# A change to a kernel

A Trainium2 kernel in Tile. Each change is traced through the code before it is run; then its result is given, and at the end why.

## The inputs

From the reference program:

~~~python
D_MODEL = 1024
BATCH = 1
SEQ = 512
DEPTH = 2
DEC_BATCH = 8
DEC_SEQ = 8
PAST_LEN = 4096
PAGE_SIZE = 128
N_BRANCH = 4
CHUNK = 64
NORM_EPS = 1e-6
MIN_FORGET = 1e-30
HG_H = 4
HG_DK = 64
HG_DV = 64
HG_W = HG_H * HG_DV
GLA_H = 4
GLA_DK = 32
GLA_DV = 64
GLA_RANK = 16
GLA_TAU = 16.0
GLA_W = GLA_H * GLA_DV
RW_H = 4
RW_N = 64
RW_W = RW_H * RW_N
RW_DECAY_RANK = 64
RW_A_RANK = 64
RW_G_RANK = 128
RW_COLS = 3 * RW_W + RW_DECAY_RANK + RW_A_RANK + RW_G_RANK
RW_LN_EPS = 64e-5
RET_H = 4
RET_DK = 64
RET_DV = 64
RET_W = RET_H * RET_DV
ROPE_BASE = 10000.0
BRANCH_W = HG_W
D_FF = 256 * (-(-(8 * D_MODEL) // (3 * 256)))
IN_WIDTHS = (HG_H * HG_DK, HG_H * HG_DK, HG_W, HG_W,
             GLA_H * GLA_DK, GLA_H * GLA_DK, GLA_W, GLA_RANK, GLA_W,
             RW_COLS,
             RET_H * RET_DK, RET_H * RET_DK, RET_W, RET_W,
             N_BRANCH * D_MODEL)
N_IN = sum(IN_WIDTHS)
RW_WIDTHS = (RW_W, RW_DECAY_RANK, RW_W, RW_W, RW_A_RANK, RW_G_RANK)
~~~

The reference program's inputs, by name, type and shape:

~~~text
x_prompt: float32 [1, 512, 1024]
x_sample: float32 [8, 8, 1024]
state_hgrn: float32 [2, 8, 4, 64, 64]
state_gla: float32 [2, 8, 4, 32, 64]
state_rwkv: float32 [2, 8, 4, 64, 64]
state_rwkv_shift: float32 [2, 8, 1024]
state_ret: float32 [2, 8, 4, 64, 64]
attn_norm_w: float32 [2, 1024]
w_in: float32 [2, 1024, 7952]
hg_lb_logits: float32 [2, 256]
hg_norm_w: float32 [2, 64]
gla_wa2: float32 [2, 16, 128]
gla_ba: float32 [2, 128]
gla_norm_w: float32 [2, 64]
rw_mu: float32 [2, 1024]
rw_w0: float32 [2, 256]
rw_w2: float32 [2, 64, 256]
rw_a0: float32 [2, 256]
rw_a2: float32 [2, 64, 256]
rw_g2: float32 [2, 128, 256]
rw_kk: float32 [2, 256]
rw_ka: float32 [2, 256]
rw_rk: float32 [2, 256]
rw_ln_w: float32 [2, 256]
rw_ln_b: float32 [2, 256]
w_branch: float32 [2, 4, 256, 1024]
w_out: float32 [2, 1024, 1024]
ffn_norm_w: float32 [2, 1024]
w_ffn_in: float32 [2, 1024, 5632]
w_ffn_out: float32 [2, 2816, 1024]
final_norm_w: float32 [1024]
~~~

## The kernel

This version passes the check below. Parts that the changes do not touch are left out, as marked.

~~~python
import math
from contextlib import ExitStack
import numpy as np
import concourse.bass as bass
import concourse.tile as tile
from concourse import mybir
from concourse.masks import make_identity
F32 = mybir.dt.float32
F16 = mybir.dt.float16
I32 = mybir.dt.int32
AF = mybir.ActivationFunctionType
ALU = mybir.AluOpType
PSUM = bass.MemoryType.PSUM
ADD, SUB, MUL, MAX, MIN = ALU.add, ALU.subtract, ALU.mult, ALU.max, ALU.min
D = 1024
SEQ = 512
NS = 64
T = SEQ + NS
HW = T // 2
DEPTH = 2
DFF = 2816
KT = D // 128
WS = 256.0
HS = 64.0
AS = 16.0
PH = 1.0 / (WS * HS)
PA = 1.0 / (WS * AS)
RMS_EPS = 1e-6
LN_EPS = 64e-5
RWC = math.exp(-0.5)
C_RW = 64
C_GL = 128
GLA_TAU = 16.0
GW = 576
RINGS = {"u": 23, "e": 6, "gs": 6, "gt": 8, "gq": 5, "gd": 4, "rd": 2, "rs": 6, "r2": 4, "r1": 3, "rk": 2, "rq": 6, "w": 4}
SIZE = {"u": 2304, "e": 1152, "gs": 2304, "gt": 1152, "gq": 512, "gd": 4608, "rd": 4608, "rs": 2304, "r2": 2304, "w": 2304,
        "r1": 1024, "rk": 1536, "rq": 512}
PS = {"b": 4, "g": 2, "r": 2}
PACE = {"rw": ("rw", "g3", "g3", 140), "hg": ("hg", "g0", "g0", 64), "gl": ("gl", "rt", "g1", 64),
        "rt": ("rt", "g2", "g2", 30)}
COL_HG, COL_GLA, COL_RW, COL_RET, COL_GATE = 0, 1024, 1808, 2832, 3856
PARAMS = [("attn_norm_w", 8), ("ffn_norm_w", 8), ("rw_w0", 2), ("rw_a0", 2), ("rw_kk", 2), ("rw_ka", 2),
          ("rw_rk", 2), ("rw_ln_w", 2), ("rw_ln_b", 2), ("hg_lb_logits", 2), ("gla_ba", 1),
          ("hg_norm_w", 1), ("gla_norm_w", 1)]
PBASE = {}
# ... lines 46 to 49 left out
PFIN = _r
NPAR = _r + 8
CF = {}
CI = {}
def host_constants():
    f = []
    pos = 0
    def put(name, a):
        nonlocal pos
        a = np.asarray(a, np.float32).reshape(128, -1)
        CF[name] = (pos, a.shape[1])
        pos += a.shape[1]
        f.append(a)
# ... lines 63 to 66 left out
    same = (h2[:, None] == h2[None, :]).astype(np.float32)
# ... lines 68 to 76 left out
    put("rw_mp", np.tile(np.concatenate([tri_s, tri_i], 1), (2, 1)))
    put("rw_ms", np.tile(np.concatenate([tri_s * blk, tri_i * blk], 1), (2, 1)))
# ... lines 79 to 93 left out
    put("scan64", np.tile((t % C_RW != 0).astype(np.float32), (128, 1)))
    put("scan8", np.tile((t[:64] % 8 != 0).astype(np.float32), (128, 1)))
# ... lines 96 to 103 left out
    posv = np.concatenate([np.arange(SEQ), 4096 + np.tile(np.arange(8), 8)]).astype(np.float32)
    ang = (posv[:, None] * inv[None, :]).astype(np.float32).astype(np.float64)
    cos, sin = np.cos(ang).T, np.sin(ang).T
    inchunk = np.concatenate([np.arange(SEQ) % C_GL, np.tile(np.arange(8), 8)])
# ... lines 108 to 127 left out
LEVELS = (64, 32, 16, 8, 4, 2, 1)
def run(steps):
    for _ in steps:
        pass
def result(steps):
    while True:
        try:
            next(steps)
        except StopIteration as e:
            return e.value
def together(a, b):
    res = [None, None]
    live = [a, b]
# ... lines 141 to 150 left out
class Net:
    def __init__(self, ctx, tc, t):
        self.tc, self.nc, self.io = tc, tc.nc, t
        nc = self.nc
        def pool(name, bufs, **k):
            return ctx.enter_context(tc.tile_pool(name=name, bufs=bufs, **k))
        self.cp = pool("const", 1)
        self.wp = pool("wraw", 4)
        self.gp = pool("misc", 1)
        self.dr = pool("dram", 2, space=bass.MemoryType.DRAM)
        self.rings = {n: pool("ring_" + n, b) for n, b in RINGS.items()}
        self.pss = {n: pool("ps_" + n, b, space=PSUM) for n, b in PS.items()}
    def t(self, ring, shape, name, dt=F32):
        assert int(np.prod(shape[1:])) * (2 if dt == F16 else 4) <= SIZE[ring], (shape, name)
        return self.rings[ring].tile(list(shape), dt, tag=ring, name=name)
    def psum(self, ring, shape, name):
        return self.pss[ring].tile(list(shape), F32, tag="p" + ring, name=name)
    def cf(self, name):
        o, n = CF[name]
        return self.cst[:, o:o + n]
    def par(self, name, l, i):
        b, n = PBASE[name]
        c = b + l * n + i
        return self.pc[:, c:c + 1]
    def wload(self, pieces, nk, ncols, rings=("w",)):
        nc = self.nc
        step = GW // ncols
        tiles, parts = [], []
        for g, k0 in enumerate(range(0, nk, step)):
            kn = min(step, nk - k0)
            n = kn * ncols
            raw = self.wp.tile([128, GW], F32, tag="raw", name="raw")
# ... lines 183 to 196 left out
    def gemm(self, ps, w, ks, c0, m, rhs, step=4):
        nc = self.nc
        for i, k in enumerate(ks):
            if i and i % step == 0:
                yield
            hi, lo = rhs(k)
            wh, wl = (a[:, c0:c0 + m] for a in w(k))
            nc.tensor.matmul(ps, wh, hi, start=i == 0, stop=False)
            nc.tensor.matmul(ps, wh, lo, start=False, stop=False)
            nc.tensor.matmul(ps, wl, hi, start=False, stop=i == len(ks) - 1)
    def split(self, out_hi, out_lo, src, scale=1.0):
        nc = self.nc
        nc.scalar.activation(out_hi, src, AF.Copy, scale=scale)
        if scale == 1.0:
            nc.vector.tensor_tensor(out_lo, src, out_hi, op=SUB)
        else:
            nc.vector.scalar_tensor_tensor(out_lo, src, scale, out_hi, op0=MUL, op1=SUB)
    def setup_x(self):
# ... lines 215 to 217 left out
        self.cst = cp.tile([128, ncf], F32, name="cst")
        self.pc = cp.tile([128, NPAR], F32, name="pc")
        self.eps = cp.tile([128, 2], F32, name="eps")
        self.xd = self.dr.tile([KT, 128, T], F32, name="xd")
# ... lines 222 to 229 left out
        def load(c):
            xt.append([self.t(("gs", "rs")[c // 3], [128, 512], "xin") for _ in range(2)])
            for q, a in enumerate(xt[c]):
                cs = slice(512 * q, 512 * q + 512)
                n = 96 if c < 5 else SEQ - 480
                nc.sync.dma_start(out=a[:n], in_=t["x_prompt"][0, 96 * c:96 * c + n, cs])
                if c == 5:
                    nc.sync.dma_start(out=a[n:96], in_=xs[:, cs])
# ... lines 238 to 246 left out
        def then():
            for c in range(3, 6):
                load(c)
            self.first_norm(0)
            for c in range(3, 6):
                self.squares(c)
        self.xss = []
        return self.mix_units(0, then)
    def squares(self, c):
        if c % 3 == 0:
            self.xss.append(self.t("rq", [128, 3, 2], "xss")[:96])
        for q, a in enumerate(self.xt[c]):
            sq = self.t("e", [128, 512], "xsq", F16)[:96]
            self.nc.scalar.activation(sq, a[:96], AF.Square, accum_out=self.xss[c // 3][:, c % 3, q:q + 1])
# ... lines 261 to 285 left out
    def setup(self):
        nc, t, cp = self.nc, self.io, self.cp
        rows = self.wp.tile([128, GW], F32, tag="raw", name="prow")[:, :128]
# ... lines 289 to 296 left out
        self.lev = cp.tile([128, 7, 64], I32, name="lev")
        self.smu = cp.tile([128, KT, 18], F32, name="smu")
# ... lines 299 to 328 left out
        self.nka = cp.tile([128, 4], F32, name="nka")
# ... lines 330 to 332 left out
        sm = cp.tile([128, 8, 2], F32, name="lbs")
# ... lines 334 to 341 left out
        self.lb = cp.tile([128, 2, 2, 2], F32, name="lb")
# ... lines 343 to 346 left out
        self.qt = [cp.tile([128, 4, 64], F32, name=f"qt{i}") for i in range(3)]
        self.qg = [cp.tile([128, 4, 64], F32, name=f"qg{i}") for i in range(3)]
        self.qm = [cp.tile([128, 4, 128], F32, name=f"qm{i}") for i in range(2)]
        self.sc = [cp.tile([128, 4, 128], F32, name=f"sc{i}") for i in range(2)]
        self.scs = cp.tile([64, 4, 64], F32, name="scs")
        self.vz = [cp.tile([128, 2, 256], F32, name=f"vz{i}") for i in range(2)]
        self.kvb = [cp.tile([128, 2, 128], F32, name=f"kvb{i}") for i in range(2)]
        self.abk = [cp.tile([128, 128], F32, name=f"abk{i}") for i in range(2)]
        self.ab = cp.tile([128, 9, 2, 64], F32, name="rw_ab")
        self.ub = cp.tile([128, 9, 2, 64], F32, name="rw_ub")
        self.bb = [cp.tile([128, 2, 64], F32, name=f"rw_bb{i}") for i in range(2)]
        self.xb = cp.tile([128, 2, 64], F32, name="rw_xb")
        self.qb = [cp.tile([128, 2, 128], F32, name=f"rt_qb{i}") for i in range(2)]
        self.nkv = 0
        for a in [*self.kvb, *self.abk, self.ab, self.ub, *self.bb, self.xb, *self.qb, *self.qt, *self.qm,
                  *self.sc, self.scs, *self.vz]:
            nc.gpsimd.memset(a, 0.0)
        self.nq = self.nqg = self.nsc = self.nvz = 0
    def chunk_sums(self, out, x, mask):
        for t0 in range(0, T, 128):
            a = self.cf(mask) if t0 < SEQ else self.cf("scan8")
            ts = slice(t0, t0 + a.shape[1])
            self.nc.vector.tensor_tensor_scan(out[:, ts], a, x[:, ts], 0.0, op0=MUL, op1=ADD)
    def sq_acc(self, k, half, last=False):
        nc = self.nc
        hs = slice(half * HW, half * HW + HW)
        sq = self.t("e" if k else "rk", [128, HW], "sq")
        nc.scalar.activation(sq, self.x[k][:, hs], AF.Square)
        self.last = sq
        if k == 0:
            self.acc[half] = sq
        elif not last:
            nc.vector.tensor_tensor(self.acc[half], self.acc[half], sq, op=ADD)
    def rstd(self, half):
        nc = self.nc
        ps = self.psum("g", [128, HW], "rps")
        nc.tensor.matmul(ps, self.cf("ones"), self.acc[half], start=True, stop=True)
        r = self.t("e", [128, HW], "rstd")
        nc.scalar.activation(r, ps, AF.Ln, scale=1.0 / D, bias=self.eps[:, 0:1])
        nc.scalar.activation(r, r, AF.Exp, scale=-0.5)
        return r
    def norm_half(self, name, l, half, keep=False):
        nc = self.nc
        hs = slice(half * HW, half * HW + HW)
        if half == 0:
            self.h = [self.t("u", [128, 2, T], f"h{k}", F16) for k in range(KT)]
        self.norm_tiles(name, l, half, self.rstd(half), [x[:, hs] for x in self.x], keep)
    def norm_tiles(self, name, l, half, r, x, keep):
        nc = self.nc
        hs = slice(half * HW, half * HW + HW)
        for k in range(KT):
            o = x[k] if keep else self.t("e", [128, HW], "nrm")
            hi, lo = self.h[k][:, 0, hs], self.h[k][:, 1, hs]
            nc.vector.scalar_tensor_tensor(o, x[k], self.par(name, l, k), r, op0=MUL, op1=MUL)
            nc.scalar.copy(hi, o)
            (nc.gpsimd if k % 3 == 2 or l == half == 0 and k % 2 else nc.vector).tensor_tensor(lo, o, hi, op=SUB)
    def hl_rhs(self, tiles, half):
        hs = slice(half * HW, half * HW + HW)
        return lambda k: (tiles[k][:, 0, hs], tiles[k][:, 1, hs])
    def proj(self, w, c0, m, evac):
        for half in range(2):
            ps = self.psum("b", [128, HW], "pb")
            yield from self.gemm(ps[:m], w, range(KT), c0, m, self.hl_rhs(self.h, half))
            evac(ps[:m], half)
            yield
    def w_in(self, l, pieces, n):
        return self.wload([(self.io["w_in"][l][:, c:c + w], o, w) for c, o, w in pieces], KT, n, self.rings_in)
    def copy_evac(self, dst, scale):
        nc = self.nc
        def f(ps, half):
            nc.scalar.activation(dst[:, half * HW:half * HW + HW], ps, AF.Copy, scale=scale)
        return f
    def silu_evac(self, dst, scale):
        nc = self.nc
        def f(ps, half):
            hs = slice(half * HW, half * HW + HW)
            th = self.t("e", [128, HW], "th")
            pc = self.t("e", [128, HW], "pcp")
            nc.scalar.activation(th, ps, AF.Tanh, scale=0.5 * PH)
            nc.scalar.activation(pc, ps, AF.Copy, scale=0.5 * PH * scale)
            nc.vector.scalar_tensor_tensor(dst[:, hs], th, 1.0, pc, op0=ADD, op1=MUL)
        return f
# ... lines 429 to 448 left out
    def load_sst(self, name, l, j):
        src = self.io[name][l].rearrange("b h k v -> h k b v")
        out = []
        for b0 in (0, 4):
            s = self.t("rs", [128, 4, 128], "sstb")
            self.nc.gpsimd.memset(s, 0.0)
            for q in range(2):
                r = slice(64 * q, 64 * q + 64)
                self.nc.sync.dma_start(out=s[r, :, r], in_=src[2 * j + q][:, b0:b0 + 4])
            out.append(s)
        return out
    def load_states(self, name, l, j=None):
        src = self.io[name][l]
        src = src.rearrange("b h k v -> (h k) b v") if j is None else src.rearrange("b (j h) k v -> j (h k) b v", j=2)[j]
        s = self.t("gs", [128, 8, 64], "sst")
        self.nc.sync.dma_start(out=s, in_=src)
        return s
    def store_state64(self, name, l, j, s):
        dst = self.io[name][l].rearrange("b h k v -> h k b v")
        for q in range(2):
            self.nc.sync.dma_start(out=dst[2 * j + q], in_=s[64 * q:64 * q + 64])
    def rw_units(self, l):
        nc = self.nc
        b = COL_RW
        self.rw = rw = {n: [None, None] for n in "RKVG"}
        rw["sh"] = sh = self.gp.tile([128, KT, 9], F32, tag="rsh", name="rsh", bufs=1)
        def unit(name, i, k, pieces):
            def f():
                w = self.w_in(l, pieces, 128)
                yield
                dst = self.t("u", [128, T], "rw_" + name.lower())
                cur = self.t("u", [128, T], "cur")
                yield from self.proj(w, 0, 128, self.copy_evac(cur, PH))
                rw[name][i] = dst
                cs = cur[:, SEQ:].rearrange("p (b i) -> p b i", b=8)
                nc.gpsimd.tensor_copy(sh[:, k, 0:1], cur[:, 511:512])
                nc.gpsimd.tensor_copy(sh[:, k, 1:9], cs[:, :, 7])
                ds_ = dst[:, SEQ:].rearrange("p (b i) -> p b i", b=8)
                nc.gpsimd.tensor_scalar(dst[:, 0:1], cur[:, 0:1], -1.0, None, op0=MUL)
                nc.gpsimd.tensor_tensor(ds_[:, :, 0], self.smu[:, k, 8 * l:8 * l + 8], cs[:, :, 0], op=SUB)
                nc.gpsimd.tensor_tensor(ds_[:, :, 1:], cs[:, :, :7], cs[:, :, 1:], op=SUB)
                nc.vector.tensor_tensor(dst[:, 1:SEQ], cur[:, 0:SEQ - 1], cur[:, 1:SEQ], op=SUB)
                mu = self.smu[:, k, 16 + l:17 + l]
                nc.vector.scalar_tensor_tensor(dst, dst, mu, cur, op0=MUL, op1=ADD)
                if name == "G":
                    if i == 0:
                        nc.scalar.activation(dst[0:64], dst[0:64], AF.Tanh)
                    else:
                        nc.scalar.activation(dst, dst, AF.Tanh, scale=0.5)
                        nc.scalar.activation(dst, dst, AF.Copy, scale=0.5, bias=0.5)
            return f
        return [unit("G", 0, 2, [(b + 256, 0, 64), (b + 832, 64, 64)]), unit("G", 1, 7, [(b + 896, 0, 128)]),
                unit("K", 0, 3, [(b + 320, 0, 128)]), unit("R", 0, 0, [(b, 0, 128)]),
                unit("V", 0, 5, [(b + 576, 0, 128)]),
                unit("K", 1, 4, [(b + 448, 0, 128)]), unit("R", 1, 1, [(b + 128, 0, 128)]),
                unit("V", 1, 6, [(b + 704, 0, 128)])]
    def rw_shift_out(self, l):
        nc, t = self.nc, self.io
        ps = self.psum("r", [128, 128], "shp")
        nc.tensor.transpose(ps[:72, :], self.rw["sh"].rearrange("p k n -> p (k n)"), self.ident)
        so = self.t("rq", [128, 128], "rsho")[:72]
        nc.scalar.copy(so, ps[:72, :])
        for k in range(KT):
            for dst, src, n in RW_TILES[k]:
                nc.sync.dma_start(out=t["prompt_rwkv_shift"][l][:, src:src + n], in_=so[9 * k:9 * k + 1, dst:dst + n])
                nc.sync.dma_start(out=t["sample_rwkv_shift"][l][:, src:src + n],
                                  in_=so[9 * k + 1:9 * k + 9, dst:dst + n])
    def rw_lora(self, l):
        nc, t = self.nc, self.io
        lw = self.gp.tile([128, 3, 256], F32, tag="rlw", name="rlw", bufs=1)
        nc.gpsimd.memset(lw[64:128, 0], 0.0)
        nc.gpsimd.memset(lw[0:64, 1], 0.0)
        nc.sync.dma_start(out=lw[0:64, 0], in_=t["rw_w2"][l])
        nc.sync.dma_start(out=lw[64:128, 1], in_=t["rw_a2"][l])
        nc.sync.dma_start(out=lw[:, 2], in_=t["rw_g2"][l])
        return lw
    def rw_lora_pair(self, l, j, lw, q, name):
        nc = self.nc
        G = self.rw["G"]
# ... lines 528 to 540 left out
    def rw_gen(self, l):
        nc = self.nc
        rw = self.rw
        lw = self.rw_lora(l)
        out = self.bo["rw"] = [None, None]
        for j in range(2):
            while rw["V"][j] is None:
                yield
            O, BN = yield from self.rwkv_pair(l, j, lw)
# ... lines 550 to 562 left out
            GO = self.rw_lora_pair(l, j, lw, 2, "rw_g")
# ... lines 564 to 571 left out
    def rwkv_pair(self, l, j, lw):
        nc = self.nc
        R, K, V = (self.rw[n][j] for n in "RKV")
        halves = [slice(0, HW), slice(HW, T)]
        def tmp(name):
            return self.t("rs", [128, T], name)
        def c9(a):
            return a.rearrange("p (c s) -> p c s", c=9)
        SG = self.rw_lora_pair(l, j, lw, 0, "rw_sg")
        yield
        A = self.rw_lora_pair(l, j, lw, 1, "rw_a")
# ... lines 583 to 590 left out
        be = sq
        nc.scalar.activation(be, K, AF.Copy, scale=self.par("rw_kk", l, j))
        nc.scalar.activation(rn, rn, AF.Ln)
        nc.scalar.activation(rn, rn, AF.Exp, scale=-0.5)
        B = tmp("rb")
        self.chunk_sums(B, SG, "scan64")
        yield
        nc.vector.tensor_tensor(be, be, rn, op=MUL)
# ... lines 599 to 609 left out
        BR = self.t("rd", [128, 9, 2, 64], "rw_br")
# ... lines 611 to 614 left out
        nc.vector.tensor_tensor(al, A, be, op=MUL)
        AB = self.ab
# ... lines 617 to 620 left out
        U = self.ub
        AR = tmp("rw_ar")
# ... lines 623 to 641 left out
        BN = tmp("rw_bn")
# ... lines 643 to 651 left out
        W = yield from inverse
        O = tmp("rw_o")
        S = None
        ahead = yield from self.rw_chunk(0, AB, BR, kp, V, O)
        sst = None
        for c in range(9):
# ... lines 658 to 662 left out
            else:
                S = yield from step
# ... lines 665 to 719 left out
        at, kt, vt = (tk[:, q] for q in range(3))
# ... lines 721 to 781 left out
    def rwkv_inverse(self, U):
# ... lines 783 to 785 left out
        W = self.t("rd", [128, 9, 128], "rw_w")
# ... lines 787 to 789 left out
        d1 = self.dr.tile([8, 9, 16, 16], F32, tag="d1", name="rw_d1")
        d2 = self.dr.tile([8, 9, 16, 16], F32, tag="d2", name="rw_d2")
# ... lines 792 to 814 left out
        def part(c0, m):
            mu = self.t("r2", [128, n, 128], "imu")
            nc.vector.tensor_tensor(mu, ub[:, c0:c0 + n], self.cf(f"rw_l{m}")[:, None, :].to_broadcast([128, n, 128]),
                                    op=MUL)
            return mu
# ... lines 820 to 850 left out
    def gla_core(self, l, q, k, v, lg, nt, load, result):
# ... lines 852 to 854 left out
        B = lg
# ... lines 856 to 872 left out
        O = [self.t("gs", [128, T], "gl_o") for _ in range(2)]
        vw = 256 // nt
        S = None
        for c in range(5):
# ... lines 877 to 906 left out
            QH = self.t("gt", [128, nt, n], "gl_qh")
            KH = self.t("gt", [128, nt, n], "gl_kh")
# ... lines 909 to 925 left out
            yield
            vz, kh, vs = self.tokens(v, [KH[:, j] for j in range(nt)], ts, n)
            yield
            ops = self.psum("g", [128, 2, 128], "gop")
            for j in range(2):
                for h in range(2):
                    nc.tensor.matmul(ops[:, j, :n], vz[:n, j, 128 * h:128 * h + 128], sc[:n, 2 * j + h, :n],
                                     start=h == 0, stop=h == 1 and (S is None or samp))
                if S is not None and not samp:
# ... lines 935 to 938 left out
            if not samp:
                kv = self.psum("g", [128, nt, vw], "gkv")
                S2 = self.t("gt", [128, nt, vw], "gs")
                for j in range(nt):
                    rhs = vz[:, j] if nt == 2 else vz.rearrange("p j a -> p (j a)")
                    rhs = rhs.rearrange("p (g a b) -> p g a b", a=4, b=64)[:, :, 0::3]
                    nc.tensor.matmul(kv[:, j], kh[:, j], rhs, start=True, stop=True)
                bm = self.cf("head") if nt == 2 else self.cf("gla_head")
                nc.vector.tensor_tensor(S2, kv, bm[:, None, :].to_broadcast([128, nt, vw]), op=MUL)
                if S is not None:
                    for j in range(nt):
                        nc.vector.scalar_tensor_tensor(S2[:, j], S[:, j], eb[:, j, 0:1], S2[:, j],
                                                       op0=MUL, op1=ADD)
                S = S2
            yield
        for j in range(nt):
            self.sample_out(O[j:j + hpt // 2], sst, qz[:, hpt * j:hpt * j + hpt])
            so = self.t("gs", [128, 8, 64], "gl_sos")
            nc.gpsimd.tensor_tensor(so, sst, eb[:, j, :, None].to_broadcast([128, 8, 64]), op=MUL)
            yield
            nc.vector.tensor_tensor(so, so, self.sample_kv(kh, vs, range(j, j + hpt // 2)), op=ADD)
            yield
            if nt == 2:
                self.store_state64("sample_hgrn", l, j, so)
                if j == 0:
                    sst = load(1)
        if nt == 1:
            nc.sync.dma_start(out=self.io["sample_gla"][l].rearrange("b h k v -> (h k) b v"), in_=so)
        for j in range(2):
            nc.vector.tensor_tensor(O[j][:, 0:SEQ:128], O[j][:, 0:SEQ:128], dv[:, j, 0:4], op=ADD)
            nc.vector.tensor_tensor(O[j][:, SEQ:T:8], O[j][:, SEQ:T:8], dv[:, j, 4:12], op=ADD)
        result += [O, S]
        yield
    def gla_level(self, q, qm, k, B, nt, ts, n, m):
        nc = self.nc
        hpt = 4 // nt
        dk = 128 // hpt
        nb = n // (2 * m)
        E = self.t("gt", [128, nt, n], f"le{nt}")
        kt = self.t("gt", [128, nt, n], f"lk{nt}")
        bb, ee = (a.rearrange("p j (b w) -> p j b w", w=2 * m) for a in (B[:, :, ts], E))
        nc.vector.tensor_tensor(ee, bb, bb[:, :, :, m:m + 1].to_broadcast([128, nt, nb, 2 * m]), op=SUB)
        for u, sign in ((0, -1.0), (1, 1.0)):
            e = ee[:, :, :, m * u:m * u + m]
            nc.scalar.activation(e, e, AF.Exp, scale=sign)
        (nc.vector if nt == 2 else nc.gpsimd).tensor_tensor(kt, k[:, :, ts], E, op=MUL)
        qt = self.padded(nt)
        if nt == 1:
            qq = qm.rearrange("p h (b u i) -> p h b u i", u=2, i=m)[:, :, :, 1]
            nc.vector.tensor_tensor(qt[:, :, :n // 2].rearrange("p h (b i) -> p h b i", i=m), qq,
                                    ee[:, :, :, m:].to_broadcast([128, 4, nb, m]), op=MUL)
            return kt, qt
        for h in range(hpt):
            r = slice(dk * h, dk * h + dk)
            qq = q[r, :, ts].rearrange("p j (b u i) -> p j b u i", u=2, i=m)[:, :, :, 1]
            qo = qt[r, h::hpt, :n // 2].rearrange("p j (b i) -> p j b i", i=m)
            nc.vector.tensor_tensor(qo, qq, ee[r, :, :, m:], op=MUL)
        return kt, qt
    def padded(self, nt):
        if nt == 2:
            self.nq += 1
            return self.qt[self.nq % 3]
        self.nqg += 1
        return self.qg[self.nqg % 3]
    def gla_pred(self, sc, ps, li, m, n):
        so = sc[:n, :, :n].rearrange("p h (b u i) -> p h b u i", u=2, i=m)[:, :, :, 1]
        mk = self.lev[:n, li, None, :n // 2].to_broadcast([n, 4, n // 2])
        self.nc.vector.copy_predicated(so, mk.rearrange("p h (b i) -> p h b i", i=m),
                                       ps[:n, :, :n // 2].rearrange("p h (b i) -> p h b i", i=m))
    def tokens(self, v, kx, ts, n):
        nc = self.nc
        nt = len(kx)
        vz = self.vz[self.nvz % 2]
        self.nvz += 1
        tps = self.psum("g", [128, 4, 128], "gtp")
        for j in range(2):
            nc.tensor.transpose(tps[:n, j], v[j][:, ts], self.ident)
        for j in range(nt):
            nc.tensor.transpose(tps[:n, 2 + j], kx[j], self.ident)
        for h in range(2):
            nc.vector.tensor_copy(vz[:n, :, 192 * h:192 * h + 64], tps[:n, 0:2, 64 * h:64 * h + 64])
        if n == 128:
            kh = self.t("gt", [128, nt, 128], "gkh")
            nc.scalar.copy(kh, tps[:, 2:2 + nt])
            return vz, kh, None
        kh = self.t("gt", [128, 2, 128], "gkh")
        vs = self.t("gq", [128, 2, 64], "gvs")
        nc.gpsimd.memset(kh, 0.0)
        for h in range(2):
            r = slice(64 * h, 64 * h + 64)
            nc.scalar.copy(vs[r], tps[:n, 0:2, r])
            if nt == 2:
                nc.scalar.copy(kh[r, :, r], tps[:n, 2:4, r])
            else:
                for j in range(2):
                    q = slice(64 * j + 32 * h, 64 * j + 32 * h + 32)
                    nc.scalar.copy(kh[r, j, q], tps[:n, 2, q])
        return vz, kh, vs
    def sample_out(self, O, sst, qz):
        nc = self.nc
        nh = 2 * len(O)
        sps = self.psum("g", [128, 4, nh, 16], "gsp")
        for p in range(4):
            nc.tensor.matmul(sps[:, p], sst[:, 2 * p:2 * p + 2].rearrange("p b v -> p (b v)"), qz[:, :, 16 * p:16 * p + 16],
                             start=True, stop=True)
        for h in range(nh):
            r = slice(64 * (h % 2), 64 * (h % 2) + 64)
            o = O[h // 2][r, SEQ:].rearrange("p (q b i) -> p q b i", b=2, i=8)
            for b in range(2):
                nc.vector.tensor_tensor(o[:, :, b], o[:, :, b], sps[64 * b:64 * b + 64, :, h, 8 * b:8 * b + 8], op=ADD)
    def sample_kv(self, kh, vs, pairs):
        nc = self.nc
        kv = self.psum("g", [128, 8, 64], "gk8")
        for i, j in enumerate(pairs):
            ve = self.t("gs", [128, 8, 64], "gve")
            nc.vector.tensor_tensor(ve, vs[:, j, None].to_broadcast([128, 8, 64]),
                                    self.cf("bmask")[:, :, None].to_broadcast([128, 8, 64]), op=MUL)
            nc.tensor.matmul(kv, kh[:, j], ve, start=i == 0, stop=i == len(pairs) - 1)
        return kv
    def hg_units(self, l):
        nc = self.nc
        b = COL_HG
        hg = self.hg = {}
        def make(name, i, evac, first=None, after=None):
            def f():
                c = b + {"q": 0, "f": 256, "v": 512, "g": 768}[name] + 128 * i
                w = self.w_in(l, [(c, 0, 128)], 128)
                yield
                if first:
                    first()
                yield from self.proj(w, 0, 128, evac(i))
                if after:
                    after(i)
            return f
        def alloc():
            hg["f"], hg["k"], hg["q"] = (self.t("gd", [128, 2, T], "hg_" + n) for n in "fkq")
        def sig(i):
            def f(ps, half):
                nc.scalar.activation(hg["f"][:, i, half * HW:half * HW + HW], ps, AF.Exp, scale=-PH)
            return f
        def forget(i):
            F, K = hg["f"][:, i], hg["k"][:, i]
            nc.scalar.activation(F, F, AF.Copy, bias=1.0)
            nc.vector.reciprocal(F, F)
            nc.scalar.activation(F, F, AF.Identity, scale=self.lb[:, l, 1, i:i + 1], bias=self.lb[:, l, 0, i:i + 1])
            nc.scalar.activation(K, F, AF.Copy, scale=-1.0, bias=1.0)
            L2.append(self.t("u", [128, T], "hg_l2"))
            nc.vector.tensor_scalar(L2[i], F, 1e-30, 2.0 ** -63, op0=MAX, op1=MIN)
            nc.vector.tensor_scalar(F, F, 2.0 ** -63, None, op0=MAX)
        def logs(i):
            forget(i)
            F = [hg["f"][:, j] for j in range(2)]
            for j in range(2):
                nc.scalar.activation(L2[j], L2[j], AF.Ln, scale=2.0 ** 63)
                nc.scalar.activation(F[j], F[j], AF.Ln)
            for j in range(2):
                nc.vector.scalar_tensor_tensor(F[j], L2[j], 0.0, F[j], op0=MIN, op1=ADD)
        L2 = []
        def tile_of(name):
            def f():
                hg.setdefault(name, []).append(self.t("u", [128, T], "hg_" + name))
            return f
        def done(i):
            hg["ready"] = i + 1
        return [make("f", 0, sig, alloc, forget), make("f", 1, sig, None, logs),
                make("q", 0, lambda i: self.silu_evac(hg["q"][:, i], 1.0)),
                make("q", 1, lambda i: self.silu_evac(hg["q"][:, i], 1.0)),
                *(make("v", i, lambda i: self.copy_evac(hg["v"][i], PH), tile_of("v")) for i in range(2)),
                *(make("g", i, lambda i: self.silu_evac(hg["g"][i], AS), tile_of("g"), done) for i in range(2))]
    def hg_gen(self, l):
        hg = self.hg
        res = []
        yield from self.gla_core(l, hg["q"], hg["k"], hg["v"], hg["f"], 2,
                                 lambda j: self.load_states("state_hgrn", l, j), res)
        O, S = res
        self.store_prompt64("prompt_hgrn", l, S)
        while hg.get("ready", 0) < 2:
            yield
        yield from self.head_rms_out(O, hg["g"], self.par("hg_norm_w", l, 0), "hg")
    def store_prompt64(self, name, l, S):
        for j in range(2):
            sp = self.t("gq", [128, 1, 64], "sop")
            for h in range(2):
                r = slice(64 * h, 64 * h + 64)
                self.nc.gpsimd.tensor_copy(sp[r, 0], S[r, j, r])
            self.store_state64(name, l, j, sp)
    def gl_units(self, l):
        nc, t = self.nc, self.io
        b = COL_GLA
        gl = self.gl = {}
        def u_a():
            w = self.w_in(l, [(b + 512, 0, 144)], 144)
            wa = self.t("e", [128, 128], "gwa")[:16]
            nc.sync.dma_start(out=wa, in_=t["gla_wa2"][l])
            yield
            a = self.t("u", [128, T], "ga")[:16]
            yield from self.proj(w, 0, 16, self.copy_evac(a, PH))
            gl["g"] = [self.t("u", [128, T], "gl_g")]
            yield from self.proj(w, 16, 128, self.silu_evac(gl["g"][0], AS))
            LG = gl["lg"] = self.t("u", [128, 1, T], "gl_lg")
            z, z1 = self.t("u", [128, T], "gl_z"), self.t("u", [128, T], "gl_z1")
            for half in range(2):
                hs = slice(half * HW, half * HW + HW)
                ps = self.psum("b", [128, HW], "zps")
                nc.tensor.matmul(ps, wa, a[:, hs], start=True, stop=True)
                nc.scalar.activation(z[:, hs], ps, AF.Identity, bias=self.par("gla_ba", l, 0))
            nc.scalar.activation(z1, z, AF.Abs)
            nc.scalar.activation(z1, z1, AF.Exp, scale=-1.0)
            nc.scalar.activation(z1, z1, AF.Ln, bias=1.0)
            nc.vector.scalar_tensor_tensor(LG[:, 0], z, 0.0, z1, op0=MIN, op1=SUB)
            nc.vector.tensor_scalar(LG, LG, 1.0 / GLA_TAU, None, op0=MUL)
        def u_x(name, off, scale):
            def f():
                w = self.w_in(l, [(b + off, 0, 128)], 128)
                yield
                gl[name] = self.t("u", [128, 1, T], "gl_" + name)
                yield from self.proj(w, 0, 128, self.copy_evac(gl[name][:, 0], scale))
            return f
        def u_v(i):
            def f():
                w = self.w_in(l, [(b + 256 + 128 * i, 0, 128)], 128)
                yield
                gl.setdefault("v", []).append(self.t("u", [128, T], "gl_v"))
                yield from self.proj(w, 0, 128, self.copy_evac(gl["v"][i], PH))
            return f
        def u_g():
            w = self.w_in(l, [(b + 656, 0, 128)], 128)
            yield
            g = self.t("u", [128, T], "gl_g")
            yield from self.proj(w, 0, 128, self.silu_evac(g, AS))
            gl["g"].append(g)
        return [u_a, u_x("q", 0, PH * 32 ** -0.5), u_x("k", 128, PH), u_v(0), u_v(1), u_g]
    def gl_gen(self, l):
        nc, t, gl = self.nc, self.io, self.gl
        res = []
        yield from self.gla_core(l, gl["q"], gl["k"], gl["v"], gl["lg"], 1, lambda j: self.load_states("state_gla", l), res)
        O, S = res
        sp = self.t("gq", [128, 64], "gsop")
# ... lines 1177 to 1179 left out
        nc.sync.dma_start(out=t["prompt_gla"][l, 0].rearrange("h k v -> (h k) v"), in_=sp)
        while len(gl.get("g", [])) < 2:
            yield
        yield from self.head_rms_out(O, gl["g"], self.par("gla_norm_w", l, 0), "gl")
    def rt_units(self, l):
        nc, t = self.nc, self.io
        b = COL_RET
        rt = self.rt = {}
        def unit(name, qq, i):
            def f():
                w = self.w_in(l, [(b + 256 * qq + 128 * i, 0, 128)], 128)
                yield
                x = self.t("u", [128, T], "rt_" + name)
                copy = self.copy_evac(x, PH)
                def rotary(ps, half):
                    hs = slice(half * HW, half * HW + HW)
                    sw, cs, sn = (self.t("e", [128, HW], n) for n in ("rt_sw", "rt_cos", "rt_sin"))
                    nc.sync.dma_start(out=cs, in_=t["c_rot"][0, :, 2 * qq + i, hs])
                    nc.sync.dma_start(out=sn, in_=t["c_rot"][1, :, 2 * qq + i, hs])
                    copy(ps, half)
                    for g in range(4):
                        s = 32 * (g ^ 1)
                        nc.sync.dma_start(out=sw[32 * g:32 * g + 32], in_=x[s:s + 32, hs])
                    nc.vector.tensor_tensor(sw, sw, sn, op=MUL)
                    nc.vector.tensor_tensor(x[:, hs], x[:, hs], cs, op=MUL)
                    nc.vector.tensor_tensor(x[:, hs], x[:, hs], sw, op=ADD)
                yield from self.proj(w, 0, 128, rotary if qq < 2 else self.silu_evac(x, AS) if name == "g" else copy)
                rt.setdefault(name, []).append(x)
            return f
        return [unit(n, qq, i) for n, qq in (("q", 0), ("k", 1), ("v", 2), ("g", 3)) for i in range(2)]
    def rt_gen(self, l):
        nc = self.nc
        Q, K, V = (self.rt[n] for n in "qkv")
        O = [self.t("gs", [128, T], "rt_o") for _ in range(2)]
        gam = self.cf("ret_g")
        S = None
        for c in range(5):
# ... lines 1217 to 1231 left out
            yield
            vz, kh, vs = self.tokens(V, [K[j][:, ts] for j in range(2)], ts, n)
            yield
            ops = self.psum("g", [128, 2, 128], "rop")
            for j in range(2):
                for h in range(2):
                    nc.tensor.matmul(ops[:, j, :n], vz[:n, j, 128 * h:128 * h + 128], sc[j][:n, h],
                                     start=h == 0, stop=h == 1 and (S is None or samp))
                if S is not None and not samp:
# ... lines 1241 to 1243 left out
            if not samp:
                kv = self.psum("g", [128, 2, 128], "rkv")
                S2 = self.t("gt", [128, 2, 128], "rts")
                for j in range(2):
                    rhs = vz[:, j].rearrange("p (a b) -> p a b", b=64)[:, 0::3]
                    nc.tensor.matmul(kv[:, j], kh[:, j], rhs, start=True, stop=True)
                nc.vector.tensor_tensor(S2, kv, self.cf("head")[:, None, :].to_broadcast([128, 2, 128]), op=MUL)
# ... lines 1251 to 1254 left out
                S = S2
# ... lines 1256 to 1266 left out
        self.store_prompt64("prompt_ret", l, S)
        while len(self.rt.get("g", [])) < 2:
            yield
        yield from self.head_rms_out(O, self.rt["g"], None, "rt")
    def gate_units(self, l, q, bi, name):
        nc, t = self.nc, self.io
        def unit(m):
            def f():
                w = self.w_in(l, [(COL_GATE + 1024 * bi + 128 * m, 0, 128)], 128)
                if m % 2 == 0:
                    self.wb = self.wload([(t["w_branch"][l, bi][:, 128 * m:128 * m + 256], 0, 256)], 2, 256)
                wb = self.wb
                yield
                bo = self.bo[name]
                if q == 0:
                    if m % 2 == 0:
                        self.mg2 = self.t("gd", [128, 2, T], f"mg{m}")
                    self.mg[m] = self.mg2[:, m % 2]
                mg = self.mg[m]
                th = []
                def evac(ps, half):
                    th.append(self.t("e", [128, HW], "gth"))
                    nc.scalar.activation(th[half], ps, AF.Tanh, scale=0.5 * PH)
                yield from self.proj(w, 0, 128, evac)
                for half in range(2):
                    hs = slice(half * HW, half * HW + HW)
                    ps = self.psum("b", [128, HW], "ub")
                    yield from self.gemm(ps, wb, range(2), 128 * (m % 2), 128, self.hl_rhs(bo, half))
                    if q == 0:
                        nc.vector.scalar_tensor_tensor(mg[:, hs], th[half], 1.0, ps, op0=ADD, op1=MUL)
                    else:
                        u = self.t("e", [128, HW], "gu")
                        nc.vector.scalar_tensor_tensor(u, th[half], 1.0, ps, op0=ADD, op1=MUL)
                        nc.gpsimd.tensor_tensor(mg[:, hs], mg[:, hs], u, op=ADD)
                    yield
            return f
        return [unit(m) for m in range(KT)]
    def tokens_gen(self):
        nc = self.nc
        while "rt" not in self.bo:
            yield
        T4 = self.T4 = [self.t("u", [128, 2, 2, HW], f"mt{i}", F16) for i in range(8)]
# ... lines 1309 to 1320 left out
    def last_gates(self, l):
        nc, t = self.nc, self.io
        pairs = [(q, bi, name, m) for q, bi, name in ((2, 3, "rt"), (3, 2, "rw")) for m in range(0, KT, 2)]
        def load(bi, m):
            c = COL_GATE + 1024 * bi + 128 * m
            a = []
            for i in range(4):
                r = [128, 4, 128]
                a.append(self.t("w", r, "sraw") if i % 2 else self.wp.tile([128, GW], F32, tag="raw", name="raw")[
                    :, :512].rearrange("p (k c) -> p k c", k=4))
                nc.sync.dma_start(out=a[i], in_=t["w_in"][l][512 * (i % 2):512 * (i % 2) + 512, c + 128 * (i // 2):c + 128 * (
                    i // 2) + 128].rearrange("(k p) c -> p k c", p=128))
            return a
        def branch(bi, m):
            out = []
            for k in range(2):
                raw = self.t("gt", [128, 256], "braw")
                nc.sync.dma_start(out=raw, in_=t["w_branch"][l, bi][128 * k:128 * k + 128, 128 * m:128 * m + 256])
                hl = self.t("gt", [128, 2, 256], "bhl", F16)
                nc.scalar.activation(hl[:, 0], raw, AF.Copy, scale=WS)
                nc.vector.scalar_tensor_tensor(hl[:, 1], raw, WS, hl[:, 0], op0=MUL, op1=SUB)
                out.append((hl[:, 0], hl[:, 1]))
            return out
# ... lines 1344 to 1348 left out
        for _ in range(4):
            next(prep[0])
        yield
        for i, (q, bi, name, m) in enumerate(pairs):
            if i + 1 < len(pairs):
                next(prep[i + 1])
            def steps():
                for s in range(7):
                    if s < 4:
                        next(prep[i])
                    if s > 2 and i + 1 < len(pairs):
                        next(prep[i + 1])
                    yield
            c = yield from self.strassen(self.sw[i], lambda j, k: [self.T4[2 * j + k // 2][:, k % 2, p] for p in range(2)],
                                         steps(), "b" if q == 2 else "r", "e", lambda a: nc.scalar.activation(a, a, AF.Tanh, scale=0.5 * PH))
            nwb = branch(pairs[i + 1][1], pairs[i + 1][3]) if i + 1 < len(pairs) else None
            for j, half in ((0, 0), (1, 1), (1, 0), (0, 1)):
                hs = slice(half * HW, half * HW + HW)
                th, mg = c[2 * j + half], self.mg[m + j]
                if q == 3 and half == j:
                    self.mh[m + j] = self.t("rs" if m < 6 else "u", [128, 2, T], f"mh{m + j}", F16)
                ps = self.psum("b", [128, HW], "ub")
                run(self.gemm(ps, lambda k: wb[k], range(2), 128 * j, 128, self.hl_rhs(self.bo[name], half)))
                u = self.t("e", [128, HW], "gu")
                nc.vector.scalar_tensor_tensor(u, th, 1.0, ps, op0=ADD, op1=MUL)
                nc.gpsimd.tensor_tensor(mg[:, hs], mg[:, hs], u, op=ADD)
                if q == 3:
                    mh = self.mh[m + j]
                    self.split(mh[:, 0, hs], mh[:, 1, hs], mg[:, hs], 0.5 * PA * AS)
                yield
            wb = nwb
    def add_x(self, m, half, ps, store, last=False):
        hs = slice(half * HW, half * HW + HW)
        x = self.x[m]
        self.nc.vector.scalar_tensor_tensor(x[:, hs], ps, PA, x[:, hs], op0=MUL, op1=ADD)
        self.sq_acc(m, half, last)
        if store:
            self.nc.sync.dma_start(out=self.xd[m][:, hs], in_=x[:, hs])
    def load_x(self, m):
        self.x[m] = self.t("u", [128, T], f"x{m}")
        self.nc.sync.dma_start(out=self.x[m], in_=self.xd[m])
    def out_proj(self, l):
        nc, t = self.nc, self.io
        def weights(m, rings):
            return self.wload([(t["w_out"][l][:, 128 * m:128 * m + 128], 0, 128)], KT, 128, rings)
        def part(m, w, half):
            ps = self.psum("b", [128, HW], "ob")
            run(self.gemm(ps, w, range(KT), 0, 128, self.hl_rhs(self.mh, half)))
            self.add_x(m, half, ps, True)
        for m in range(4):
            self.load_x(m)
            w = weights(m, ("w",))
            for half in range(2):
                part(m, w, half)
        ws = {}
        for m in range(4, KT):
            self.load_x(m)
            ws[m] = weights(m, ("gd",))
        self.wf = [self.ffn_weights(l, m, r) for m, r in enumerate(("w", "gs", "r2"))]
        for half in range(2):
            for m in range(4, KT):
                part(m, ws[m], half)
                if half == 1 and m == 4:
                    self.norm_half("ffn_norm_w", l, 0, True)
    def ffn_weights(self, l, m, ring):
        return [self.wload([(self.io["w_ffn_in"][l][:, o + 128 * m:o + 128 * m + 128], 0, 128)], KT, 128, (ring,))
                for o in (0, DFF)]
    def mix_units(self, l, then=None):
        self.bo, self.mg, self.mh = {}, [None] * KT, [None] * KT
        rw, hg, gl, rt = self.rw_units(l), self.hg_units(l), self.gl_units(l), self.rt_units(l)
        g = [self.gate_units(l, q, b, n) for q, (b, n) in enumerate(((0, "hg"), (1, "gl")))]
        units, at = [], {}
        for name, us in (("", hg[:6]), ("hg", rw[:5]), ("rw", gl[:5]), ("gl", hg[6:]), ("x", rw[5:] + gl[5:]), ("g0", g[0]),
                         ("rtu", rt[:6]), ("rt", rt[6:]), ("g1", g[1])):
            at[name] = len(units)
            units += us
        at["g2"] = len(units)
        at["g3"] = at["g2"] + KT
        at["end"] = at["g3"] + KT
        units = [f() for f in units] + [self.last_gates(l)]
        for i, r in enumerate((("rd",), ("rd",), ("w",))):
            self.rings_in = r
            next(units[i])
            if then and i == 0:
                then()
        self.rings_in = ("w",)
        return units, at
    def mix(self, l, prepared):
        units, at = prepared
        for half in range(2):
            for i in range(3):
                for _ in range(2):
                    next(units[i])
                if half == 0 and i == 0:
                    if l:
                        self.norm_half("attn_norm_w", l, 1)
                    else:
                        self.first_norm(1)
                        setup = self.setup()
                        next(setup)
                if l == 0 and half == 1 and i == 0:
                    run(setup)
        gens = [[self.tokens_gen(), "tokens", at["g2"] - 1.5, at["g2"], at["g2"], 5, 0]]
        gens += [[getattr(self, n + "_gen")(l), n, at[PACE[n][0]], at[PACE[n][1]], at[PACE[n][2]], PACE[n][3], 0]
                for n in PACE]
        def advance(pos, drain):
            for g in gens:
                gen, n, start, end, due, steps, _ = g
                while g[0] is not None and pos >= start and (
                        g[6] < steps * (pos - start) / (end - start) or drain and pos >= due):
                    g[6] += 1
                    try:
                        next(gen)
                    except StopIteration:
                        g[0] = None
        next(units[3])
        last = len(units) - 1
        for i, u in enumerate(units):
            advance(i, True)
            k = 0
            for _ in u:
                k += 1
                if i < last:
                    if 3 <= i and (k == 2 or k == 4 and i == last - 1):
                        next(units[i + 1])
                    advance(i + min(k, 5) / 6, False)
                else:
                    advance(i + (at["end"] - i) * k / (18 * KT), True)
        advance(at["end"], True)
    def strassen_tokens(self):
        nc = self.nc
        out = [self.t("gd", [128, 4, 2, HW], f"st{i}", F16) for i in range(4)]
        h0, h1 = slice(0, HW), slice(HW, T)
        src = []
        for k in range(4):
            b11, b12, b21, b22 = (self.x[k + o][:, h] for o in (0, 4) for h in (h0, h1))
            for i, (dst, a, b) in enumerate(((b11, b12, b11), (b12, b22, b12), (b22, b22, b11), (b21, b21, b22))):
                nc.gpsimd.tensor_tensor(dst, a, b, op=SUB)
                src.append(((0, 2, 1, 3)[i], k, dst))
        yield out
        for i in (3, 1, 0, 2):
            for j, k, dst in src:
                if i == j:
                    self.split(out[i][:, k, 0], out[i][:, k, 1], dst)
            yield out
    def strassen_weights(self, key, load, ring, **rings):
# ... lines 1495 to 1497 left out
        def split(name, a):
            hl = w[name] = self.t(rings.get(name, ring), [128, 2, 4, 128], "h" + name, F16)
            nc.scalar.activation(hl[:, 0], a, AF.Copy, scale=WS)
            nc.vector.scalar_tensor_tensor(hl[:, 1], a, WS, hl[:, 0], op0=MUL, op1=SUB)
        def add(dst, a, b, op):
            nc.gpsimd.tensor_tensor(dst, a, b, op=op)
# ... lines 1504 to 1516 left out
        def product(ring, a, rhs):
            ps = self.psum(ring, [128, HW], "fs" + a)
            for k in range(4):
                hi, lo = rhs(k)
                nc.tensor.matmul(ps, w[a][:, 0, k], hi, start=k == 0, stop=False)
                nc.tensor.matmul(ps, w[a][:, 0, k], lo, start=False, stop=False)
                nc.tensor.matmul(ps, w[a][:, 1, k], hi, start=False, stop=k == 3)
                if k % 2:
                    yield
            next(prep, None)
            return ps
        def b(o, hs):
            return lambda k: (self.h[k + o][:, 0, hs], self.h[k + o][:, 1, hs])
        def tt(i):
            return lambda k: t(i, k)
        def plus(a, p, name):
            o = self.t(ring if name[1] == "c" else "gt", [128, HW], name)
            nc.vector.tensor_tensor(o, a, p, op=ADD)
            if then and name[1] == "c":
                then(o)
            return o
# ... lines 1538 to 1549 left out
    def ffn(self, l):
# ... lines 1551 to 1554 left out
        def gated(m, half, g, u):
            hs = slice(half * HW, half * HW + HW)
            if act[m] is None:
                act[m] = self.t(rings[m], [128, 2, T], f"fa{m}", F16)
            sg = self.t("e", [128, HW], "fsg")
            nc.scalar.activation(sg, g, AF.Silu, scale=PH)
            y = self.t("e", [128, HW], "fy")
            nc.vector.scalar_tensor_tensor(y, u, PH * AS, sg, op0=MUL, op1=MUL)
            self.split(act[m][:, 0, hs], act[m][:, 1, hs], y)
        def up(m, w, half):
            ps = [self.psum("b", [128, HW], "fb") for _ in range(2)]
            for p, w_ in zip(ps, w):
                run(self.gemm(p, w_, range(KT), 0, 128, self.hl_rhs(self.h, half)))
            gated(m, half, *ps)
        def load(m):
            q = []
            for o in (0, DFF):
# ... lines 1572 to 1577 left out
                for i in range(2):
                    if o and i:
                        a = self.t("w", [128, 4, 128], "sraw")
                    else:
                        a = self.wp.tile([128, GW], F32, tag="raw", name="raw")[:, :512].rearrange("p (k c) -> p k c", k=4)
# ... lines 1583 to 1602 left out
        for m in range(3, nm):
# ... lines 1604 to 1607 left out
            def steps():
                for q in range(7):
                    if q < 4:
                        next(now)
                    if q > 2 and then:
                        next(then)
                    yield
            w = self.sw[m]
            g0, g1, u0, u1 = result(self.strassen(w, lambda i, k: (T4[i][:, k, 0], T4[i][:, k, 1]), steps(), "r", "gt"))
            gated(m, 0, g0, u0)
            gated(m, 1, g1, u1)
        def weights(m, rings=("w",)):
            return self.wload([(t["w_ffn_out"][l][:, 128 * m:128 * m + 128], 0, 128)], nm, 128, rings)
        def down(m, w, half, then=None):
            ps = self.psum("b", [128, HW], "xb")
            for i, _ in enumerate(self.gemm(ps, w, range(nm), 0, 128, self.hl_rhs(act, half))):
                if i == 3 and then:
                    then()
            self.add_x(m, half, ps, l + 1 < DEPTH, l + 1 == DEPTH and m == KT - 1)
# ... lines 1627 to 1655 left out
        def turn(k):
            x = self.x[k][:, half * HW:half * HW + HW]
            nc.scalar.activation(x, x, AF.Copy, scale=self.pc[:, PFIN + k:PFIN + k + 1])
            for c in range(3):
                if k % 4 == 0:
                    ps[c, k // 4] = self.psum("bgr"[c], [128, 4, 128], "yps")[:96]
                nc.tensor.transpose(ps[c, k // 4][:, k % 4], x[:, 96 * c:96 * c + 96], self.ident)
# ... lines 1663 to 1686 left out
    def run(self):
        units = self.setup_x()
        for l in range(DEPTH):
            self.mix(l, units)
            self.out_proj(l)
            units = self.ffn(l)
RW_TILES = [[(0, 0, 128)], [(0, 128, 128)], [(0, 256, 64), (64, 832, 64)], [(0, 320, 128)], [(0, 448, 128)],
            [(0, 576, 128)], [(0, 704, 128)], [(0, 896, 128)]]
INS = ["x_prompt", "x_sample", "state_hgrn", "state_gla", "state_rwkv", "state_rwkv_shift", "state_ret",
# ... lines 1696 to 1698 left out
OUTS = [("y_prompt", (1, 512, 1024)), ("y_sample", (8, 8, 1024)),
# ... lines 1700 to 1703 left out
def build(tc, **t):
    with ExitStack() as ctx:
        Net(ctx, tc, t).run()
def kernel(**inputs):
# ... lines 1708 to 1713 left out
    aps = {n: nc.dram_tensor("in_" + n, a.shape, mybir.dt.from_np(a.dtype), kind="ExternalInput").ap()
           for n, a in arrays.items()}
    for n, s in OUTS:
        aps[n] = nc.dram_tensor("out_" + n, s, F32, kind="ExternalOutput").ap()
# ... lines 1718 to 1722 left out
~~~

## The check

Each version is built for the chip and then run in the instruction-level simulator with its race detector on. The run must end, and the outputs must be finite and agree with the reference within bounds. A version can fail by a data race, a semaphore race, a deadlock, NaN or inf, wrong values, a read of memory that it has not written, or a refusal by the build. The simulator fills memory that was never written with NaN and refuses most reads of bytes that still belong to an earlier tile. Tile gives a tile its slot at its first write; tiles of one tag take their slots in the order in which the code first writes them, while other ready work may be reordered; a deadlock over slots is found when the kernel is built.

## Change 1, to the kernel above

~~~diff
--- before.py
+++ after.py
@@ -1418,8 +1418,8 @@
         rw, hg, gl, rt = self.rw_units(l), self.hg_units(l), self.gl_units(l), self.rt_units(l)
         g = [self.gate_units(l, q, b, n) for q, (b, n) in enumerate(((0, "hg"), (1, "gl")))]
         units, at = [], {}
-        for name, us in (("", hg[:6]), ("hg", rw[:5]), ("rw", gl[:5]), ("gl", hg[6:]), ("x", rw[5:] + gl[5:]), ("g0", g[0]),
-                         ("rtu", rt[:6]), ("rt", rt[6:]), ("g1", g[1])):
+        for name, us in (("", hg[:6]), ("hg", rw[:5]), ("rw", gl[:5]), ("gl", hg[6:]), ("x", rw[5:] + gl[5:]), ("rtu", rt[:6]),
+                         ("rt", rt[6:]), ("g0", g[0]), ("g1", g[1])):
             at[name] = len(units)
             units += us
         at["g2"] = len(units)
~~~

### Trace

1. The diff, one hunk.
   - In `mix_units`, group `("g0", g[0])` moves from before `("rtu", rt[:6])` to after `("rt", rt[6:])`.
   - No shape or tag changes. The `at` indices used by `PACE` change, and with them the interleaving of users of rings u (23), e (6), gs (6), gt (8), gd (4) and PSUM b, g and r.

2. Indices.
   - Group sizes: hg[:6] takes 0-5, rw[:5] 6-10, gl[:5] 11-15, hg[6:] 16-17, and x (3+1) 18-21.
   - Before: g0=22, rtu=30, rt=36, g1=38, g2=46, g3=54, end=62.
   - After: rtu=22, rt=28, g0=30, g1=38, g2=46, g3=54, end=62.
   - hg ran 6..22 with due 22, and now runs 6..30 with due 30.
   - gl ran 16..36 with due 38, and now runs 16..28 with due 38.
   - rt ran 36..46, and now runs 28..46. rw is unchanged.

3. Does any consumer run before its producer is traced?
   - `rt_gen` reads `self.rt[n] for n in "qkv"`. Its start is 28, and units 22-27 made those tiles. The g pair comes from units 28-29, and `while len(self.rt.get("g", [])) < 2: yield` covers it.
   - Gate unit 30 reads `self.bo["hg"]` after its first yield. `advance(30, True)` drains hg first, since due is 30. The early `next(units[i + 1])` stops before the `bo` read.
   - Unit 38 reads `bo["gl"]`, which is drained at 38.
   - `tokens_gen` waits for "rt" in `bo`, and both are drained at 46. Names and order hold.

4. Ring gd, 4 slots: `hg["f"], hg["k"], hg["q"]` take 3 and four `mg` tiles follow. hg is fully traced before `mg0` at unit 30, so its releases do not sit behind `mg`. The rt units use no gd. This ring is unaffected.

5. Pace of the two `gla_core` generators, both budgeted 64 steps.
   - hg step s now falls at 6 + 0.375s, and gl step s at 16 + 0.1875s. They meet at s = 53.3, position 26.
   - Before, hg was at 6 + 0.25s and gl at 16 + 0.3125s. hg ended by 22, when gl had made about 19 steps.
   - The sample part now coincides for both, near the end of the budget. The exact yield count is left out, but both run the same function.

6. What does that part hold in gs, 6 slots?
   - `O = [self.t("gs", ...) for _ in range(2)]` lives through the core in each: 4 slots for hg plus gl.
   - `load_states` gives `s = self.t("gs", [128, 8, 64], "sst")`. Then `so = self.t("gs", ...)` is written from `sst`, and `sample_kv` takes `ve = self.t("gs", ...)`.
   - Before, while hg sampled (position about 18 to 19, before gl first writes its O): hg O 2, sst, so = 4. After `so` is written sst is free and `gve` fits, again 4. The ring was not full and progressed.

7. The same place after the change, near position 26.
   - hg O 2 and gl O 2 leave two slots. If hg sst and gl sst are both written, all 6 are held.
   - The next first write in gs is either `so`. Its input sst cannot be freed until `so` has been written, and `so` has no slot.
   - Neither O pair can go: each is still read and written by `sample_out`, the `dv` additions and `head_rms_out`.
   - If instead one side holds sst and so while the other's sst is next in tag order, the holder needs `gve` after that sst. gl sst takes the slot freed by hg sst, and `gve` finds none. hg so waits on `kv` from that `gve`, gl so waits for a slot, and the ring closes again.
   - hg does this twice (`if j == 0: sst = load(1)`), widening the overlap.

8. Could sst be loaded where no overlap arises? The line of the first load is left out. A later load is likely. With a load around chunk 4, gl loads near step 45, position about 24.5. hg is then near step 49, with its samples ahead.

9. Ring u, briefly.
   - At the end of unit 29, branch outputs not counted: h 8, hg g 2, rw G 2, V0, K1, R1, V1, gl g 2, rt 8 = 26 if none has been released, against 23.
   - At the old unit 37 hg g was gone and V0 probably too, so about 23. Blocked `silu_evac` calls hold e tiles `th` and `pc`, and `head_rms_out` may need e. Its lines are left out, so this is a second, possible cycle over slots.

10. DRAM, PSUM and semaphores: no manual waits are printed here, and Tile orders conflicting accesses in traced order, so a race is unlikely.

11. Forecast: tracing order stays legal, but two sample phases now share gs with four O tiles resident. A cycle over slots found at build is met first, with the u/e pressure behind it. Uncertainty remains over the unseen yields and the first sst load.

Verdict before the run: it deadlocks (chance of passing: 17 in 100).

### Result

The version deadlocked.

~~~text
DeadlockException: Deadlock detected!
Tile gl_sos_3640 (needed by I-3641, InstTensorTensor from kernel.py::957) is waiting for a slot of tag 'gs' of pool 'ring_gs' (bufs=6); all of that tag's slots are held by gl_o_2169, gl_o_2170, gl_o_991, gl_o_992, sst_3132, sst_3587.
Tile pb_4290 (needed by I-4291, InstMatmult from kernel.py::204) is waiting for a slot of tag 'pb' (without tag= or offset=, a tile's tag is its name) of pool 'ps_b' (bufs=4); all of that tag's slots are held by pb_4036, pb_4093, pb_4171, pb_4233.
Tile whl_4486 (needed by I-4487, InstActivation from kernel.py::193) is waiting for a slot of tag 'w' of pool 'ring_w' (bufs=4); all of that tag's slots are held by whl_4206, whl_4211, whl_4336, whl_4341.
Tile raw_4633 (needed by I-4634, InstDMACopy from kernel.py::185) is waiting for a slot of tag 'raw' (without tag= or offset=, a tile's tag is its name) of pool 'wraw' (bufs=4); all of that tag's slots are held by raw_4484, raw_4489, raw_4494, raw_4628.
Tile sraw_9669 (needed by I-9670, InstDMACopy from kernel.py::1575) is waiting for a slot of tag 'rd' of pool 'ring_rd' (bufs=2); all of that tag's slots are held by sraw_9224, sraw_9226.
If the tiles on a line above must be live at the same time, raise bufs= for their tag or give some of them another tag.
  line 1718, in kernel: with tile.TileContext(nc) as tc:
~~~

## Trying a fix

Steps 6 and 7 found it. `gl_sos_3640` wants a seventh `gs` slot: four `gl_o` tiles are the two live O pairs, while `sst_3132` and `sst_3587` hold the other two. Step 5 gives the source, pace ends moved by `g0` and `rt`. The `PACE` names must separate the sample phases again.

~~~diff
--- before.py
+++ after.py
@@ -37,5 +37,5 @@
         "r1": 1024, "rk": 1536, "rq": 512}
 PS = {"b": 4, "g": 2, "r": 2}
-PACE = {"rw": ("rw", "g3", "g3", 140), "hg": ("hg", "g0", "g0", 64), "gl": ("gl", "rt", "g1", 64),
+PACE = {"rw": ("rw", "g3", "g3", 140), "hg": ("hg", "rtu", "rtu", 64), "gl": ("gl", "g0", "rt", 64),
         "rt": ("rt", "g2", "g2", 30)}
 COL_HG, COL_GLA, COL_RW, COL_RET, COL_GATE = 0, 1024, 1808, 2832, 3856
~~~

hg again runs 6..22 and drains at 22, when gl has about 27 of 64 steps, so one sample phase uses `gs` at a time. gl drains at 28, before the first step of rt, so their O pairs and samples do not pile up either. The new risk is ring u: rt tiles may coexist with branch outputs kept for the later gates, likely near or above 23, and `silu_evac` then holds `e` tiles. The rt core should free its inputs without either. Chance of passing: 64 in 100.

The patched version passed the check.

The run confirms that the `gs` cycle is gone with `g0` still behind the rt units; the patched version was not run on a chip. It cures the fault and gives up the longer hg span and gl's drain at 38: gl is now paced towards 30 and drained at 28. The two `PACE` changes were not tested apart, so a need for gl's is not proven. The forecast on `u` and `e` rests partly on left-out lines. So does the claim that gl has not reached its sample part after about 27 steps, since the first `sst` load and some of the yields of `gla_core` are not printed.

## Why change 1 failed

The deciding rule, from Tile's slot sharing, is that tiles of one tag that must live at once may not exceed `bufs`, and that a tile which feeds another is freed only after that other is written.

Before the change these lines were protected by pace alone: `at["g0"]` was 22, so hg was drained before gl's sample part. `PACE` names groups, and moving a group moved that limit without any edit to `PACE`.

On a chip. The build stops while the instructions are being ordered, so no program exists and nothing reaches a chip.

The trace in hindsight. The forecast was right, for the right cause. Step 7's first branch is the reported state, and the pacing in step 5 recounts correctly.

Step 8 inferred a late first `sst` load from left-out lines. The ids of the two `sst` tiles, far after those of the `gl_o` tiles, support it. Step 9's pressure on rings u and e was offered only as possible. The message lists neither tag as waiting, and the patched version, which keeps the new unit order, builds and passes, so that order alone closes no cycle there. Which of the two cores owns `gl_sos_3640` stays open.

To carry over. When units are reordered and positions such as `at[...]` pace generators that share a ring, recompute each generator's span and count the ring's live tiles where their phases now coincide, including an output whose input must hold its slot until the output is written.
